# A change to a kernel

A Trainium2 kernel in raw Bass. Each change is traced through the code before it is run; then its result is given, and at the end why.

## The inputs

From the reference program:

~~~python
D_MODEL = 2048
BATCH = 1
SEQ = 256
DEPTH = 1
HEAD_DIM = 128
N_GDN_HEADS = 8
N_MOBA_HEADS = 8
GDN_WIDTH = N_GDN_HEADS * HEAD_DIM
MOBA_WIDTH = N_MOBA_HEADS * HEAD_DIM
MIX_WIDTH = GDN_WIDTH + MOBA_WIDTH
IN_PROJ_WIDTH = 4 * GDN_WIDTH + 2 * N_GDN_HEADS + 3 * MOBA_WIDTH
GDN_CONV = 4
GDN_CHUNK = 64
MOBA_BLOCK = 256
MOBA_TOPK = 3
MOBA_Q_CHUNK = 64
REL_BUCKETS = 32
REL_MAX_DIST = 128
MEM_LEN = 256
N_XATTN_HEADS = 4
XATTN_WIDTH = N_XATTN_HEADS * HEAD_DIM
D_FF = 5632
FFN_CONV = 3
EPS = 1e-6
NEG = -1e30
DEPTH_2 = 2
N_A_LAYERS = max(DEPTH_2 // 2, 1)
N_B_LAYERS = DEPTH_2 - N_A_LAYERS
SSM_EXPAND = 2
D_INNER = SSM_EXPAND * D_MODEL
SSM_HEAD_DIM = 64
SSM_HEADS = D_INNER // SSM_HEAD_DIM
SSM_GROUPS = 8
D_STATE = 128
D_CONV = 4
CHUNK = 128
GN = SSM_GROUPS * D_STATE
CONV_DIM = D_INNER + 2 * GN
D_IN_PROJ = D_INNER + CONV_DIM + SSM_HEADS
ATT_HEAD_DIM = 64
ATT_HEADS = D_MODEL // ATT_HEAD_DIM
KV_HEADS = 4
Q_PER_KV = ATT_HEADS // KV_HEADS
WINDOW = 128
def setup_inputs(seed=0):
    out = dict(first_inputs(seed))
    for name, value in second_inputs(seed + 1).items():
        if name != "x":
            out[name + "_2"] = value
    return out
def setup_inputs(seed=0):
    import zlib
    import numpy as np
    out = dict(_drawn_inputs(seed))
    spreads = {}
    factors = {'gdn_norm_g': 7.437,
     'moba_norm_g': 4.18,
     'xattn_norm_g': 8.0,
     'mem_norm_g': 8.0,
     'ffn_norm_g': 4.477,
     'ffn_conv_b': 6.281,
     'a_conv_b_2': 6.036,
     'a_d_2': 2.733,
     'a_norm_w_2': 64.003,
     'kv_b_2': 8.0,
     'b_q_bias_2': 194.851,
     'b_sinks_2': 36.624}
    for name, (base, spread) in spreads.items():
        noise = np.random.default_rng([zlib.crc32(name.encode()), seed]).standard_normal(out[name].shape)
        drawn = base * np.exp(spread * noise) if base else spread * noise
        out[name] = __import__('jax').numpy.asarray(drawn.astype(out[name].dtype))
    for name, factor in factors.items():
        out[name] = (out[name] * factor).astype(out[name].dtype)
    return out
~~~

## The kernel

This version passes the check below. Parts that the changes do not touch are left out, as marked.

~~~python
import math
from collections import deque
from contextlib import ExitStack
import concourse.bass as bass
from concourse import mybir
import numpy as np
F32 = mybir.dt.float32
F32R = mybir.dt.float32r
I32 = mybir.dt.int32
ACT = mybir.ActivationFunctionType
ALU = mybir.AluOpType
AX = mybir.AxisListType
P = 128
S = 256
# ... lines 15 to 76 left out
    def up(self, *event, also=None, frees=None):
        self.n += 1
        self.at[event] = self.n
        if also is not None:
            self.at[also] = self.n
        if frees is not None:
            self.freed[frees] = (self.name, self.n)
        return self.handle, 1
# ... lines 85 to 88 left out
    def of(self, *event):
        return self.handle, self.counts[self.name][event] if self.counts else 1
class Line:
    def __init__(self, engine):
        self.engine, self.seen = engine, {}
    def wait_ge(self, handle, count):
        if self.seen.get(handle.num, 0) < count:
            self.seen[handle.num] = count
            self.engine.wait_ge(handle, count)
GDN = [None, None, "sq", ["sums", "eg"], None, ["rows", "tv"], None, ["kk", "tt"], None, "l0", None, "a1", "b1", "a2", "b2", "a3", "b3", "a4", "b4",
       "a5", "b5", "a6", "b6", "v0", "st", "xx", "v1", "o", "ns", None, "nr", "lo"]
ATT = ["tb", ["lg", "v"], "sm", "sn", None, "bk", "pv", "ns", "nr", "lo"]
XAT = ["lg", "sn", None, "tr", "o"]
SSM = ["u0", ["cb", "x0", "x1", "ds"], None, ["st", "l0"], "u1", ["yo", "ec", "y0"], None, None, "l1", None, "y1", "sq", None,
       None, "ns", None, "nr", "lo"]
SWA = [None, "rope", None, "lg", "sm", "sn", None, None, None, "bk", None, "pv", "lo"]
GAPS = (1, 2, 1, 2, 2)
BANKS = {
    ("gdn", "sums"): ("S", "D"), ("gdn", "eg"): ("E",), ("gdn", "rows"): ("Q", "K", "B"), ("gdn", "tv"): ("V",), ("gdn", "tt"): ("T",),
    ("gdn", "kk"): ("A", "C"), ("gdn", "l0"): ("0",), ("gdn", "v0"): ("v0",), ("gdn", "st"): ("st",),
    ("gdn", "xx"): ("xx",), ("gdn", "v1"): ("v1",), ("gdn", "o"): ("o",), ("gdn", "ns"): ("ns",),
    ("gdn", "nr"): ("nr",),
    ("att", "v"): ("v",), ("att", "lg"): ("l0", "l1"), ("att", "bk"): ("k0", "k1"), ("att", "pv"): ("o",),
    ("att", "ns"): ("ns",), ("att", "nr"): ("nr",),
    ("xat", "lg"): ("l",), ("xat", "tr"): ("t",), ("xat", "o"): ("o",),
    ("ssm", "cb"): ("c",), ("ssm", "x0"): ("x0",), ("ssm", "x1"): ("x1",), ("ssm", "ds"): ("d",),
    ("ssm", "st"): ("s",), ("ssm", "ec"): ("e",), ("ssm", "yo"): ("y",), ("ssm", "l0"): ("l00", "l01"), ("ssm", "y0"): ("y0",),
    ("ssm", "l1"): ("l10", "l11"), ("ssm", "y1"): ("y1",), ("ssm", "ns"): ("ns",), ("ssm", "nr"): ("nr",),
# ... lines 117 to 123 stand in the diff
    BANKS["gdn", f"a{l}"] = ("a",) if l == 1 else ("a", "t")
    BANKS["gdn", f"b{l}"] = ("b",)
class Plan:
    def __init__(self):
        self.steps, self.products, self.chunks = [], {}, []
        self.bank, self.before = {}, {}
        self.ring = deque(range(3, 8))
        self.held = {i: None for i in range(8)}
        self.evacs, self.small, self.turn = deque(), deque(), 0
        self.issued = self.split = self.used = 0
        self.late = True
        self.convs = self.gates = self.big = 0
        self.bigs = []
# ... lines 137 to 142 stand in the diff
            self.ring.append(i)
        self.bank[label], self.before[label] = i, self.held[i]
        self.held[i] = label
    def step(self, kind, *what):
        for b in BANKS.get((kind, what[1] if kind == "ln" else what[-1] if what else None), ()):
            self.give_bank((kind, *what, b))
        self.steps.append((kind, *what))
    def slot(self):
        self.turn += 1
        for _ in range(len(self.small)):
            task, names, gap, due = self.small.popleft()
            if self.turn < due:
                self.small.append((task, names, gap, due))
                continue
            for name in names[0] if isinstance(names[0], list) else [names[0]]:
                if name is not None:
                    self.step(*task, *(name if isinstance(name, tuple) else (name,)))
            if names[1:]:
                self.small.append((task, names[1:], gap, self.turn + gap))
        for _ in range(len(self.evacs)):
            key, names = self.evacs.popleft()
            if names[0] is not None:
                self.step(names[0], key)
            if names[1:]:
                self.evacs.append((key, names[1:]))
    def begin(self, task, names, gap=1, first=1):
        self.small.append((task, names, gap, self.turn + first))
# ... lines 170 to 174 left out
    def pump(self, upto):
        while self.split < upto:
            while self.issued < self.split + RAW - 1:
                self.step("issue", self.issued)
                self.issued += 1
            self.step("split", self.split)
            self.split += 1
            while self.issued < self.split + RAW - 1:
                self.step("issue", self.issued)
                self.issued += 1
    def use(self, chunk):
        i = self.used
        self.used += 1
        self.chunks.append(chunk)
        self.pump(i + AHEAD + (not self.late))
        return i
    def more(self, i):
        if self.late:
            self.pump(i + 1 + AHEAD)
    def product(self, key, name, m, src, kt, evac, parts=None, **more):
        parts = parts or [(k, min(k + CK, kt)) for k in range(0, kt, CK)]
        p = self.products[key] = dict(name=name, m=m, src=src, kt=kt, evac=evac, at=0, **more)
        self.number(key, p)
        for k0, k1 in parts:
            i = self.use((name, m, k0, k1, 1))
            if k1 - k0 > 4:
                self.step("half", key, i, k0, k0 + 4, k0, False)
                self.slot()
                self.more(i)
                self.step("half", key, i, k0 + 4, k1, k0, True)
            else:
                self.step("half", key, i, k0, k1, k0, True)
# ... lines 207 to 220 left out
    def evac(self, key, p):
# ... lines 222 to 224 left out
        self.step("evac", key)
        self.low_parts()
        if p["evac"] == "up":
            self.lows.append(("lowup", key[1]))
        v = VERSION.get(key[:-1])
        if v is not None:
            self.lows.append(("xlow", v, key[-1]))
        layer = LAYER.get(key[:-1])
        if layer is not None and 0 < key[-1] < 15:
            self.lows.append(("lnsq", layer, key[-1]))
        if p["evac"] in ("conv", "gate"):
            self.evacs.append((key, [None, "convA", "gateA", "cB"] if p["evac"] == "conv" else [None, "gateA", "cB"]))
        if p["evac"] == "kv" and key[1] > 3:
            self.begin(("kvt", key[1]), ["t"], 1, 2)
        if p["evac"] == "bkv":
            if key[1] < 2:
                self.begin(("kd", key[1]), [None, "rope"])
            else:
                self.begin(("vd", key[1]), [None, None, None, None, "t"])
    def low_parts(self):
        for what in self.lows:
            self.step(*what)
        self.lows = []
    def ln(self, layer):
# ... lines 249 to 255 stand in the diff
    def three(self, keys, name, src, evac):
        for m, key in enumerate(keys):
            self.products[key] = dict(name=name, m=m, src=src, kt=16, evac=evac, at=0)
            self.number(key, self.products[key])
        first = self.used
        for k0 in (0, CK):
            self.chunks += [(name, m, k0, k0 + CK, 1) for m in range(3)]
# ... lines 263 to 271 stand in the diff
                self.step("half", key, i, k1, k1 + 4, k1 // CK * CK, k1 % CK > 0)
                if k1 % CK:
                    self.pump(i + 5)
                if k1 < 8:
                    self.step("ln", 0, "pair", 2 + k1 // 4 * 3 + n)
                if k1 == 12:
                    self.evac(key, self.products[key])
                self.slot()
    def pair(self, name, m, src, kt):
        i = self.use((name, m, 0, kt, 2))
        bank, prior = self.big % 3, self.bigs[-3]
        for j in range(2):
            key = ("xo", m + j)
            self.products[key] = dict(name=name, m=m + j, src=src, kt=kt, evac="pair", at=j * kt, bank=bank, prior=prior, col=j * S)
            self.step("half", key, i, 0, kt, 0, j == 1)
        self.bigs.append(key)
        self.big += 1
        self.step("two", m)
        self.low_parts()
        self.lows += [("xlow", 2, m), ("xlow", 2, m + 1)]
        self.slot()
    def project(self, key, name, places, kt, parts=None, part=0):
        for m in range(16):
            self.product((key, part, m), name, part * 16 + m, places, kt, "res", parts=parts)
        self.low_parts()
    def norm(self, v, gap=1, first=2):
        self.begin(("norm", v), ["sums", "rows"], gap, first)
# ... lines 299 to 301 left out
SMALL = {
    "gdn": ("sums", "eg", "rows", "tv", "kk", "tt", "l0", "v0", "st", "xx", "v1", "o", "ns", "nr"), "att": ("lg", "v", "bk", "pv", "ns", "nr"),
    "xat": ("lg", "tr", "o"), "ssm": ("cb", "x0", "x1", "ds", "st", "ec", "l0", "l1", "yo", "y0", "y1", "ns", "nr"),
    "swa": ("lg", "bk", "pv"), "norm": ("sums", "rows"), "mem": ("tok", "rows"), "time": ("t",), "mid": ("s",), "toep": ("t",),
    "ba": ("p", "b"), "kvt": ("t",), "vd": ("t",),
}
def small(step):
    kind, name = step[0], step[-1]
# ... lines 310 to 312 left out
def opened(steps):
    places, here, run, last = set(), None, 0, None
    for step in [*steps, ("dt",)]:
        if small(step):
# ... lines 317 to 319 left out
            here, run, last = None, 0, step
        elif step[0] == "half":
            key, k0, k1 = step[1], step[3], step[4]
# ... lines 323 to 328 left out
def make_plan():
    q = Plan()
    q.step("start")
    q.issued = 4
    for k in range(16):
        if k in (4, 10):
            q.step("split", k // 6)
        q.step("xsplit", k)
    for i in range(8):
        if i in (2, 6):
            q.step("split", 2 + i // 6)
        q.step("xsquare", i)
    q.split = 4
    q.held_back = []
    q.begin(("norm", 0), ["sums", "rows"], 2, 7)
    for pr in range(4):
        for nm, base in (("q", 0), ("k", 8), ("v", 16)):
            for j in range(2):
                q.product(("g" + nm, pr, j), "w_in", base + 2 * pr + j, 0, 16, "conv", K=4, cw="gdn_cw", ci=base + 2 * pr + j)
                if pr == 0 and nm == "k" and j == 0:
# ... lines 349 to 352 left out
                    q.give_bank(("ba", "p"))
                    q.step("ba", q.use(("w_ba", 0, 0, 2, 1)), "p")
                    q.begin(("ba",), ["b", "t", "e", "r", "l", "g"])
                if pr == 0 and nm == "v" and j == 1:
                    q.begin(("toep",), ["t", None, None, "copies"])
# ... lines 358 to 377 left out
    for what in ("B", 14), ("B", 15), ("L", 14), ("L", 15):
        q.step("mem", *what)
# ... lines 380 to 408 left out
    for kk in range(0, 16, 8):
        i = q.use(("w_dt", 0, kk, kk + 8, 1))
        for k in (kk, kk + 4):
            q.step("dt", i, k, kk)
# ... lines 413 to 444 left out
    for j in range(8):
        q.step("ln", 1, "pair", j)
    q.step("finish")
    n = len(q.chunks)
    q.steps = [s for s in q.steps if s[0] not in ("issue", "split") or s[1] < n + (s[0] == "split")]
# ... lines 450 to 471 left out
def program(nc, d, out, plan, counts, released):
# ... lines 473 to 512 left out
    def T1(i):
        return t1s[:, i, :]
# ... lines 515 to 526 left out
    def bank(*label):
        return banks[plan.bank[label]]
# ... lines 529 to 535 left out
    pe_prod, pe_chunk, pe_norm, pe_ba, pe_toep = (signal("pe_" + n) for n in ("prod", "chunk", "norm", "ba", "toep"))
    pe_gdn, pe_att, pe_mem, pe_xat, pe_dt, pe_ssm, pe_kv, pe_swa, pe_ln = (
        signal("pe_" + n) for n in ("gdn", "att", "mem", "xat", "dt", "ssm", "kv", "swa", "ln"))
    act_w, act_x, act_sq, act_cv, act_os, act_ba, act_toep = (
        signal("act_" + n) for n in ("w", "x", "sq", "cv", "os", "ba", "toep"))
    act_gdn, act_att, act_mem, act_xat, act_dt, act_ssm, act_rot, act_kv, act_swa, act_ln, act_res = (
        signal("act_" + n) for n in ("gdn", "att", "mem", "xat", "dt", "ssm", "rot", "kv", "swa", "ln", "res"))
    dve_w, dve_x, dve_ev, dve_cv, dve_os, dve_ba, dve_norm = (
        signal("dve_" + n) for n in ("w", "x", "ev", "cv", "os", "ba", "norm"))
    dve_gdn, dve_att, dve_mem, dve_xat, dve_dt, dve_ssm, dve_rot, dve_kv, dve_swa, dve_ln = (
# ... lines 546 to 549 left out
    def emptied(label):
        before = plan.before[label]
# ... lines 552 to 555 left out
    def x_last(v):
        return plan.last_of[v]
    conv_keys = [k for k, p in plan.products.items() if p["evac"] == "conv"]
    gate_keys = [k for k, p in plan.products.items() if p["evac"] in ("conv", "gate")]
    def chunk_n(i):
        name, m, k0, k1, nm = plan.chunks[i]
# ... lines 562 to 566 left out
    def places_of(key):
        return plan.products[key]["src"]
# ... lines 569 to 595 left out
    def moving(key, k):
        src = plan.products[key]["src"]
# ... lines 598 to 624 left out
    def tensor(pe):
# ... lines 626 to 643 left out
        def in_two(to, weights, x, first):
            mm(to[:, 0:P], weights, x[:, 0:P], start=first, stop=False)
            mm(to[:, P:S], weights, x[:, P:S], start=False, stop=False)
        def half_of(key, i, k0, k1, c0, last):
            p = plan.products[key]
# ... lines 649 to 655 left out
            for k in range(k0, k1):
# ... lines 657 to 664 left out
                if (key, k) in plan.opened:
# ... lines 666 to 674 left out
        def ba(*what):
            if what[-1] == "p":
                i = what[0]
                to = free(("ba", "p"))[0:16, 0:S]
# ... lines 679 to 687 left out
                m.then_inc(*pe_prod.up("ba", also=("chunk", i)))
            elif what[-1] == "b":
                to = free(("ba", "b", "t"))
# ... lines 691 to 693 left out
        def toep(name):
# ... lines 695 to 698 left out
            to = free(("toep", "t", "t"))
# ... lines 700 to 1020 left out
        def mid(layer, *name):
            if name[0] == "s":
                to = free(("mid", layer, "s", "s"))
                w.wait_ge(*pool_acc.of("mid", layer, 15))
                mm(to[:, 0:S], ones, ACC[:, :], start=True, stop=True).then_inc(
                    *pe_ln.up("mid", layer))
        def ln(layer, name, m=None):
            if name == "stat":
                last, squares, square = XT[:, 15, :], T1(6), T1(3)
                to = free(("ln", layer, name, "m"))
                w.wait_ge(*pool_acc.of("ln", layer, 14))
                mm(to[:, 0:S], ones, ACC[:, :], start=True, stop=False)
                w.wait_ge(*dve_ev.of(("bo", 1, 15) if layer else ("so", 3, 15)))
                mm(to[:, 0:S], ones, last, start=False, stop=True).then_inc(*pe_ln.up("mean", layer))
                to = free(("ln", layer, name, "k"))
                for c in range(2):
                    mm(to[:, c:c + 1], ACC[:, quarter(c)], ones[:, 0:1], start=True, stop=False)
                    mm(to[:, c:c + 1], last[:, quarter(c)], ones[:, 0:1], start=False, stop=True)
                w.wait_ge(*dve_ln.of("sqs", layer, 14))
                w.wait_ge(*act_ln.of("sq", layer, 15))
                for c in range(2):
                    mm(to[:, 2 + c:3 + c], squares[:, quarter(c)], ones[:, 0:1], start=True, stop=False)
                    m = mm(to[:, 2 + c:3 + c], square[:, quarter(c)], ones[:, 0:1], start=False, stop=True)
                m.then_inc(*pe_ln.up("cols", layer))
            elif name == "sub":
                to = free(("ln", layer, name, m, "c"))
                w.wait_ge(*dve_ln.of("mu", layer))
                for j in range(2):
# ... lines 1049 to 1055 stand in the diff
        def vd(m, name):
            to = free(("vd", m, "t", "t"))
            w.wait_ge(*dve_ev.of(("bkv", m)))
            transposed(to, [T1(m)[:, 0:P], T1(m)[:, P:S]]).then_inc(*pe_kv.up("b", m))
        def swa(ti, name):
            kv = ti // 4
            q2 = T1(6 + ti % 2)
            lg, pt = (T2(1 + 4 * (ti % 4)), T2(2 + 4 * (ti % 4))), (T2(3 + 4 * (ti % 4)), T2(4 + 4 * (ti % 4)))
            if name == "lg":
                w.wait_ge(*pool_swa.of("q2", ti))
                w.wait_ge(*ld_kd[kv].of(1))
                for h in range(2):
                    hs = slice(64 * h, 64 * h + 64)
                    to = free(("swa", ti, "lg", f"l{h}"))
                    mm(to[:, 0:P], q2[hs, 0:P], KM[hs, kv, 0:P], start=True, stop=True)
                    mm(to[:, P:3 * P], q2[hs, P:S], KM[hs, kv, :], start=True, stop=True).then_inc(
                        *pe_swa.up("lg", ti, h))
            elif name == "bk":
                for h in range(2):
                    to = free(("swa", ti, "bk", f"k{h}"))
                    w.wait_ge(*(act_swa if h else dve_swa).of("sn", ti, h))
                    transposed(to, [lg[h][:, quarter(i)] for i in range(3)]).then_inc(*pe_swa.up("bk", ti, h))
            elif name == "pv":
                to = free(("swa", ti, "pv", "o"))
                w.wait_ge(*act_swa.of("pt", ti, 1))
                w.wait_ge(*act_kv.of("b", 3))
                for h in range(2):
                    o = to[64 * h:64 * h + 64, 0:S]
                    vc = slice(64 * (kv % 2), 64 * (kv % 2) + 64)
                    mm(o, VM[:, kv // 2, 0, vc], pt[h][:, 0:S], start=True, stop=False)
                    m = mm(o[:, P:S], VM[:, kv // 2, 1, vc], pt[h][:, S:3 * P], start=False, stop=True)
                m.then_inc(*pe_swa.up("o", ti))
        does = {"half": half_of, "ba": ba, "toep": toep, "norm": norm, "gdn": gdn, "att": att, "mem": mem,
                "kvt": kvt, "xat": xat, "dt": dt, "time": time, "ssm": ssm, "mid": mid, "ln": ln, "vd": vd, "swa": swa}
        for kind, *what in plan.steps:
            if kind in does:
                does[kind](*what)
    @block.scalar
# ... lines 1094 to 1101 stand in the diff
                w.wait_ge(*pe_prod.of("chunk", i - HL))
            act.activation(WH[:, s, 0:n], WR[:, r, 0:n], ACT.Copy).then_inc(*act_w.up(i))
        def x_high(v, k):
            if v:
                w.wait_ge(*pe_prod.of(x_last(v - 1)))
            act.activation(XH[:, k, :], XT[:, k, :], ACT.Copy, scale=pc(SPLIT_G[v], k)).then_inc(*act_x.up(v, k))
        def square_place(v, k):
            return T1(9 if k == 15 else 4 + k % 2)
        def x_square(v, k):
            if 2 <= k < 15:
                w.wait_ge(*pool_acc.of(v, k - 2))
            if k == 15:
                w.wait_ge(*(pe_norm.of("sums", 1) if v > 1 else pe_ba.of("b")))
            act.activation(square_place(v, k), XT[:, k, :], ACT.Square).then_inc(*act_sq.up(v, k))
        def xsplit(k):
            w.wait_ge(*ld_par.of("par"))
            w.wait_ge(*ld_x[k // 4].of(0))
            x_high(0, k)
        def xsquare(i):
            act.activation(h2(T2(8 + i)), XT[:, 2 * i:2 * i + 2, :], ACT.Square).then_inc(*act_sq.up(0, i))
        def store(stage, i, source):
            reader = os_reader(stage, i)
            if reader:
                w.wait_ge(*pe_prod.of(reader))
            act.activation(OS(os_place(stage, i))[0], source, ACT.Copy).then_inc(*act_os.up(stage, i))
        def ba(*what):
            name = what[-1]
            beta, sb_, sc = SM(0), SM(11), SM(12)
            if name == "t":
                to = bank("ba", "b", "t")[:, 0:2 * P].rearrange("p (c x) -> p x c", c=2)
# ... lines 1132 to 1143 left out
        def toep(name):
# ... lines 1145 to 1147 left out
            act.activation(T2(17)[0:8, 0:384], bank("toep", "t", "t")[0:8, 0:384], ACT.Copy).then_inc(
                *act_toep.up("t", frees=("toep", "t", "t")))
        def conv_a(key):
            p = plan.products[key]
# ... lines 1152 to 1158 left out
            if key[0][0] == "g":
                act.activation(y, b[:, at], ACT.Copy, scale=tap).then_inc(*act_cv.up("y", key))
# ... lines 1161 to 1169 left out
        def gate_a(key):
            p = plan.products[key]
# ... lines 1172 to 1178 left out
        def gdn(pr, name):
# ... lines 1180 to 1195 left out
            elif name[0] == "a":
# ... lines 1197 to 1200 left out
                act.activation(blocks(pm, l, 0), packed(from_bank(name, "a")[:, 0:S], l), ACT.Copy).then_inc(
                    *act_gdn.up("pm", pr, l, frees=("gdn", pr, name, "a")))
                if l > 1:
                    w.wait_ge(*pe_gdn.of("t", pr, l - 1))
                    act.activation(blocks(T2(TT), l - 1, 1), blocks(from_bank(name, "t")[:, :], l - 1, 1),
                                   ACT.Copy).then_inc(*act_gdn.up("TT", pr, l - 1, frees=("gdn", pr, name, "t")))
            elif name in ("v0", "st", "v1"):
# ... lines 1208 to 1211 left out
                act.activation(place, from_bank(name, name)[:, 0:S], ACT.Copy).then_inc(
# ... lines 1213 to 1220 left out
        def att(pr, name):
            q, k, v, vt, *lg = (T2(i) for i in SETS[pr % 2])
            if name == "v":
# ... lines 1224 to 1229 left out
                act.activation(vt, bank("att", pr, "v", "v")[:, :], ACT.Copy).then_inc(
# ... lines 1231 to 1239 left out
            elif name == "sn":
                m = SM(14 + 2 * (pr % 2) + 1)
                w.wait_ge(*dve_att.of("inv", pr, 1))
                act.activation(lg[1][:, 0:P], lg[1][:, 0:P], ACT.Copy, scale=m[:, 8:9])
                act.activation(lg[1][:, P:3 * P], lg[1][:, P:3 * P], ACT.Copy, scale=m[:, 9:10]).then_inc(
                    *act_att.up("sn", pr, 1))
            elif name == "bk":
                w.wait_ge(*pe_att.of("lg", pr, 1))
                for j, pt in enumerate((q, k)):
                    w.wait_ge(*pe_att.of("bk", pr, j))
                    act.activation(pt[:, 0:384], bank("att", pr, "bk", f"k{j}")[:, 0:384], ACT.Copy).then_inc(
# ... lines 1251 to 1258 left out
        def mem(*what):
# ... lines 1260 to 1267 left out
            if name == "B":
# ... lines 1269 to 1272 left out
                act.activation(OS(MPLACE[k])[0], mem_tile(k), ACT.Copy, scale=pc("mem_g", k)).then_inc(
                    *act_os.up("mem", k))
        def kvt(m, name):
            w.wait_ge(*pe_kv.of("x", m))
            act.activation(VM[:, m - 4, :, :].rearrange("p a b -> p (a b)"), bank("kvt", m, "t", "t")[:, 0:S],
                           ACT.Copy).then_inc(*act_kv.up("x", m, frees=("kvt", m, "t", "t")))
        def xat(h, name):
# ... lines 1280 to 1286 left out
            elif name == "tr":
                w.wait_ge(*pe_xat.of("tr", h))
                act.activation(T2(4 + h), bank("xat", h, "tr", "t")[:, :], ACT.Copy).then_inc(
# ... lines 1290 to 1311 left out
        def evac(key):
# ... lines 1313 to 1321 left out
            if key[0] == "wg":
# ... lines 1323 to 1326 left out
                act.activation(T1(8), banks[plan.products[key]["bank"]][:, 0:S], ACT.Tanh, scale=0.5).then_inc(
# ... lines 1328 to 1339 left out
        def ssm(g, name):
# ... lines 1341 to 1347 left out
            elif name == "st":
                w.wait_ge(*pe_ssm.of("st", g))
                act.activation(T2(XSC), bank("ssm", g, "st", "s")[:, :], ACT.Copy).then_inc(
# ... lines 1351 to 1359 left out
            elif name == "yo":
                if g:
                    w.wait_ge(*dve_os.of("ssm", 4 * g - 1))
                for i in range(4):
                    y = T2(YY[i // 2])[:, half(i % 2)]
                    w.wait_ge(*pool_ssm.of("d", g, i))
                    act.activation(y, (xs0, xs1)[i // 2][:, half(i % 2)], ACT.Copy, scale=SM(14 + i)[:, 0:1]).then_inc(
# ... lines 1367 to 1371 left out
                    w.wait_ge(*pe_ssm.of("ns", g - 1))
                for c in range(2):
                    w.wait_ge(*pe_ssm.of("l", g, name[1], c))
                    act.activation(T2(GU[c]), bank("ssm", g, name, f"{name}{c}")[:, :], ACT.Exp).then_inc(
                        *act_ssm.up("gu", g, name[1], c, frees=("ssm", g, name, f"{name}{c}")))
            elif name == "sq":
                w.wait_ge(*pe_ssm.of("y", g, 1))
                for hq in range(2):
                    w.wait_ge(*dve_ssm.of("y3", g, hq))
                    act.activation(T2(GU[hq]), T2(YY[hq]), ACT.Square).then_inc(*act_ssm.up("sq", g, hq))
            elif name == "nr":
                for i in range(4):
                    w.wait_ge(*dve_ssm.of("y4", g, i))
                    store("ssm", 4 * g + i, T2(YY[i // 2])[:, half(i % 2)])
        def rot(name):
            if name[0] == "s":
                which = int(name[1])
                w.wait_ge(*dve_rot.of("c", which))
                act.activation(turned[:, half(which)], turned[:, half(which)], ACT.Sin).then_inc(*act_rot.up(which))
        def ln_square(layer, key):
            m = key[-1]
            w.wait_ge(*dve_ev.of(key))
            if m == 0:
                w.wait_ge(*dve_os.of(*(("swa", 15) if layer else ("ssm", 31))))
            if m > 3:
# ... lines 1397 to 1407 stand in the diff
                bias = pc("ln_b", 16 * layer + m)
                w.wait_ge(*dve_ln.of("b", layer, m))
                if layer or m % 2:
                    act.activation(XT[:, m, :], XT[:, m, :], ACT.Identity, bias=bias).then_inc(*act_ln.up("x", layer, m))
                if layer == 0:
                    w.wait_ge(*pe_prod.of(x_last(3)))
                    if m % 2:
                        w.wait_ge(*act_ln.of("x", 0, m))
                        act.activation(XH[:, m, :], XT[:, m, :], ACT.Copy).then_inc(*act_x.up(4, m))
                    else:
                        act.activation(XH[:, m, :], XT[:, m, :], ACT.Identity, bias=bias).then_inc(*act_x.up(4, m))
        def mid(layer, *name):
            if name[0] == "x":
                m = name[1]
                w.wait_ge(*(pool_x if m % 2 else dve_x).of(4, m))
                if m % 2:
                    act.activation(XT[:, m, :], XT[:, m, :], ACT.Copy, scale=ALPHA).then_inc(*act_res.up("x4", m))
                else:
                    w.wait_ge(*pool_ln.of("b2"))
                    act.activation(XT[:, m, :], XT[:, m, :], ACT.Identity, scale=ALPHA, bias=SM(22)[:, m:m + 1]).then_inc(
                        *act_res.up("x4", m))
        def vd(m, name):
            w.wait_ge(*pe_kv.of("b", m))
            w.wait_ge(*pe_ssm.of("l", 7, "1", 1))
            act.activation(VM[:, m - 2, :, :].rearrange("p a b -> p (a b)"), bank("vd", m, "t", "t")[:, 0:S],
                           ACT.Copy).then_inc(*act_kv.up("b", m, frees=("vd", m, "t", "t")))
        def swa(ti, name):
            lg, pt = (T2(1 + 4 * (ti % 4)), T2(2 + 4 * (ti % 4))), (T2(3 + 4 * (ti % 4)), T2(4 + 4 * (ti % 4)))
            if name == "sm":
                for h in range(2):
                    m = SM(2 * (ti % 4) + h)
                    w.wait_ge(*dve_swa.of("neg", ti, h))
                    act.activation(lg[h][:, 0:P], lg[h][:, 0:P], ACT.Exp, bias=m[:, 2:3], accum_out=m[:, 4:5]).then_inc(
                        *act_swa.up("e0", ti, h))
                    act.activation(lg[h][:, P:3 * P], lg[h][:, P:3 * P], ACT.Exp, bias=m[:, 3:4],
                                   accum_out=m[:, 5:6]).then_inc(*act_swa.up("e1", ti, h))
                    act.activation(m[:, 6:8], m[:, 2:4], ACT.Exp, bias=pc("sinks", 2 * ti + h)).then_inc(
                        *act_swa.up("e2", ti, h))
            elif name == "sn":
                m = SM(2 * (ti % 4) + 1)
                w.wait_ge(*dve_swa.of("inv", ti, 1))
                act.activation(lg[1][:, 0:P], lg[1][:, 0:P], ACT.Copy, scale=m[:, 8:9])
                act.activation(lg[1][:, P:3 * P], lg[1][:, P:3 * P], ACT.Copy, scale=m[:, 9:10]).then_inc(
                    *act_swa.up("sn", ti, 1))
            elif name == "bk":
                if ti > 3:
                    w.wait_ge(*pe_swa.of("o", ti - 4))
                for h in range(2):
                    w.wait_ge(*pe_swa.of("bk", ti, h))
                    act.activation(pt[h][:, 0:384], bank("swa", ti, "bk", f"k{h}")[:, 0:384], ACT.Copy).then_inc(
                        *act_swa.up("pt", ti, h, frees=("swa", ti, "bk", f"k{h}")))
# ... lines 1459 to 1465 stand in the diff
            if kind in does:
                does[kind](*what)
    @block.vector
    def vector(dve):
        w = Line(dve)
        def split(i):
            if i:
                low(i - 1)
        def low(i):
            n, r, s = chunk_n(i), i % RAW, i % HL
            w.wait_ge(*act_w.of(i))
            dve.tensor_tensor(WL[:, s, 0:n], WR[:, r, 0:n], WH[:, s, 0:n].bitcast(F32), ALU.subtract).then_inc(
                *dve_w.up(i))
        def x_low(v, k):
            w.wait_ge(*act_x.of(v, k))
            dve.scalar_tensor_tensor(XL[:, k, :], XT[:, k, :], pc(SPLIT_G[v], k), XH[:, k, :].bitcast(F32),
                                     ALU.mult, ALU.subtract).then_inc(*dve_x.up(v, k))
        def xsplit(k):
            w.wait_ge(*ld_par.of("par"))
            x_low(0, k)
        def store(stage, i, source):
            w.wait_ge(*act_os.of(stage, i))
            h, l = OS(os_place(stage, i))
            dve.tensor_tensor(l, source, h.bitcast(F32), ALU.subtract).then_inc(*dve_os.up(stage, i))
# ... lines 1490 to 1504 left out
        def ba(*what):
# ... lines 1506 to 1509 left out
            if name == "b":
                w.wait_ge(*dve_norm.of("rb", 0))
                w.wait_ge(*pe_prod.of("ba"))
                b1 = T1(9)
                dve.tensor_tensor(b1[0:16, :], bank("ba", "p")[0:16, 0:S], RB[0:16, :], ALU.mult).then_inc(
                    *dve_ba.up("b1", frees=("ba", "p")))
            elif name == "t":
                to = bank("ba", "b", "t")[:, 0:2 * P].rearrange("p (c x) -> p x c", c=2)
                w.wait_ge(*act_ba.of("beta"))
                dve.tensor_scalar(beta, beta, 0.5, 0.5, ALU.mult, ALU.add).then_inc(*dve_ba.up("beta"))
                dve.tensor_tensor(hc(sa), to[:, 8:16, :], bc(pc("dt_b", 0, 8), 2), ALU.add).then_inc(
                    *dve_ba.up("dt", frees=("ba", "b", "t")))
# ... lines 1522 to 1529 left out
        def xsquare(i):
# ... lines 1531 to 1550 left out
        def conv_a(key):
            p = plan.products[key]
# ... lines 1553 to 1561 left out
        def conv_b(key):
            n = plan.products[key]["n"]
# ... lines 1564 to 1587 left out
        def centred(name, part, m):
            layer = 0 if name == "so" else 1
            w.wait_ge(*dve_ln.of("mid", layer))
            w.wait_ge(*pool_acc.of("mid", layer, 15))
            dve.tensor_tensor(XT[:, m, :], XT[:, m, :], RB[:, :] if layer else T1(7), ALU.subtract).then_inc(
                *dve_ln.up("mid", layer, m))
        def evac(key):
            p = plan.products[key]
# ... lines 1596 to 1620 left out
            elif kind == "res":
# ... lines 1622 to 1633 left out
                elif name == "so":
                    if key[1] == 0:
                        w.wait_ge(*dve_dt.of("x3", m))
                    elif key[1] == 1:
                        w.wait_ge(*dve_ln.of("mid", 0, m))
                    else:
                        w.wait_ge(*dve_ev.of(("so", key[1] - 1, m)))
                elif key[1] == 0:
                    w.wait_ge(*dve_ln.of("mid", 1, m))
# ... lines 1643 to 1664 left out
            elif kind == "bkv":
                m = key[1]
                w.wait_ge(*pe_ln.of("cols", 0))
# ... lines 1668 to 1682 left out
        def two(m):
# ... lines 1684 to 1689 left out
            dve.tensor_tensor(pair, pair, h2(banks[plan.products["xo", m]["bank"]][:, :]), ALU.add).then_inc(
# ... lines 1691 to 1703 left out
                dve.tensor_scalar(SM(GB)[:, 0:8], from_bank("S")[:, 0:8], 0.25, 1e-6, ALU.mult, ALU.add).then_inc(
                    *dve_gdn.up("ms", pr, frees=releases("S")))
# ... lines 1706 to 1717 left out
                dve.tensor_scalar(SM(B5)[:, 0:4], beta, 0.5, None, ALU.mult).then_inc(*dve_gdn.up("b5", pr))
# ... lines 1719 to 1877 left out
        def time(*what):
# ... lines 1879 to 1892 left out
            elif what[0] == "t":
# ... lines 1894 to 1901 left out
                dve.tensor_copy(rates[0].bitcast(F32R), steps).then_inc(*dve_dt.up("high"))
                w.wait_ge(*dve_dt.of("high"))
# ... lines 1904 to 1906 left out
                dve.tensor_scalar(ACC[:, :], RB[:, :], ALPHA, None, ALU.mult).then_inc(*dve_dt.up("rows"))
# ... lines 1908 to 2027 left out
        def ln_squares(layer, m):
            w.wait_ge(*act_ln.of("sq", layer, m))
            if m == 1:
                w.wait_ge(*(pe_swa.of("lg", 15, 1) if layer else pe_dt.of("t")))
            else:
                w.wait_ge(*dve_ln.of("sqs", layer, m - 1))
            dve.tensor_tensor(T1(6), T1(6) if m > 1 else T1(0), T1(m % 4), ALU.add).then_inc(*dve_ln.up("sqs", layer, m))
        def mid(layer, *name):
            mu = RB[:, :] if layer else T1(7)
            if name[0] == "s":
                w.wait_ge(*pe_ln.of("mid", layer))
                dve.tensor_scalar(mu, bank("mid", layer, "s", "s")[:, 0:S], 1.0 / 2048, None, ALU.mult).then_inc(
                    *dve_ln.up("mid", layer, frees=("mid", layer, "s", "s")))
        def ln(layer, name, j=None):
            mu = T1(7)
            def centred(m):
                pair = XT[:, m:m + 2, :]
                dve.tensor_tensor(pair, pair, rep(mu, 2), ALU.add).then_inc(*dve_ln.up("sub", layer, m))
            def x_low(m):
                w.wait_ge(*act_x.of(4, m))
                dve.scalar_tensor_tensor(XL[:, m, :], XT[:, m, :], pc("ln_b", m), XH[:, m, :].bitcast(F32), ALU.add,
                                         ALU.subtract).then_inc(*dve_x.up(4, m))
            if name == "stat":
                w.wait_ge(*pe_ln.of("mean", layer))
                if layer:
                    w.wait_ge(*pe_swa.of("lg", 15, 1))
                dve.tensor_scalar(mu, bank("ln", layer, "stat", "m")[:, 0:S], -1.0 / 2048, None, ALU.mult).then_inc(
                    *dve_ln.up("mu", layer, frees=("ln", layer, "stat", "m")))
                w.wait_ge(*pool_acc.of("ln", layer, 14))
                w.wait_ge(*act_ln.of("sq", layer, 15))
                w.wait_ge(*dve_ln.of("mu", layer))
                centred(0)
                w.wait_ge(*pe_ln.of("cols", layer))
                mean, var = SM(20)[:, 0:2], SM(20)[:, 2:4]
                dve.tensor_scalar(SM(20)[:, 0:4], bank("ln", layer, "stat", "k")[:, 0:4], 1.0 / 2048, None,
                                  ALU.mult).then_inc(*dve_ln.up("cols", layer, frees=("ln", layer, "stat", "k")))
                w.wait_ge(*dve_ln.of("cols", layer))
                dve.tensor_tensor(mean, mean, mean, ALU.mult).then_inc(*dve_ln.up("mean2", layer))
                w.wait_ge(*dve_ln.of("mean2", layer))
                dve.tensor_tensor(var, var, mean, ALU.subtract).then_inc(*dve_ln.up("var", layer))
                w.wait_ge(*dve_ln.of("var", layer))
                dve.tensor_scalar(var, var, 0.0, 1e-5, ALU.max, ALU.add).then_inc(*dve_ln.up("ms", layer))
                centred(2)
                centred(8)
# ... lines 2072 to 2089 stand in the diff
                    x_low(2 * j)
        def rope(source, *who):
            w.wait_ge(*act_rot.of(1))
            if len(rope_users) > 0:
                w.wait_ge(*pool_swa.of(*rope_users[-1]))
            rope_users.append(who)
            for a in range(0, P, 64):
                for i, o in ((a, a + 32), (a + 32, a)):
                    last = dve.tensor_tensor(T1(9)[o:o + 32, :], source[i:i + 32, :], turned[i:i + 32, 0:S], ALU.mult)
                    last.then_inc(*dve_swa.up("u", o, *who))
        rope_users = []
        def kd(m, name):
            w.wait_ge(*dve_ev.of(("bkv", m)))
            rope(T1(m), "k", m)
        def swa(ti, name):
            lg = T2(1 + 4 * (ti % 4)), T2(2 + 4 * (ti % 4))
            if name == "rope":
                w.wait_ge(*dve_ev.of(("wq", ti)))
                rope(T1(4 + ti % 2), "q2", ti)
            elif name == "lg":
                if ti > 3:
                    w.wait_ge(*pe_swa.of("bk", ti - 4, 1))
                else:
                    w.wait_ge(*pe_ln.of("cols", 0))
                for h in range(2):
# ... lines 2115 to 2140 left out
        does = {"split": split, "xsplit": xsplit, "xsquare": xsquare, "ba": ba, "norm": norm, "convA": conv_a, "cB": conv_b, "gdn": gdn,
                "att": att, "mem": mem, "xat": xat, "evac": evac, "two": two, "xlow": x_low, "lowup": store_up, "time": time, "ssm": ssm, "rot": rot, "mid": mid, "lnsq": ln_squares, "ln": ln,
                "kd": kd, "swa": swa}
        for kind, *what in plan.steps:
            if kind in does:
                does[kind](*what)
    @block.gpsimd
    def gpsimd(pool):
        w = Line(pool)
        mult, add = ALU.mult, ALU.add
# ... lines 2151 to 2160 left out
        def xsquare(i):
# ... lines 2162 to 2194 left out
        def add_mid(layer, m):
            w.wait_ge(*(act_res.of("x4", m) if layer else dve_ev.of(("so", 0, m))))
            if m == 0:
                w.wait_ge(*(pe_ln.of("cols", 0) if layer else dve_dt.of("x3", 15)))
# ... lines 2199 to 2205 left out
        def add_x(layer, key):
# ... lines 2207 to 2210 left out
            if m == 0:
                w.wait_ge(*pe_ln.of("mid", layer))
                pool.tensor_copy(ACC[:, :], XT[:, 0, :]).then_inc(*pool_acc.up("ln", layer, 0))
            else:
                w.wait_ge(*pool_acc.of("ln", layer, m - 1))
                pool.tensor_tensor(ACC[:, :], ACC[:, :], XT[:, m, :], add).then_inc(*pool_acc.up("ln", layer, m))
# ... lines 2217 to 2222 left out
        def evac(key):
            p = plan.products[key]
# ... lines 2225 to 2342 left out
                pool.tensor_tensor(T2(GU[0]), T2(GU[0]), T2(GU[1]), add).then_inc(*pool_ssm.up("both", g))
# ... lines 2344 to 2353 left out
        def ln(layer, name, j=None):
            def centred(layer, m):
                pair = XT[:, m:m + 2, :]
                pool.tensor_tensor(pair, pair, rep(T1(7), 2), add).then_inc(*pool_ln.up("sub", layer, m))
            if name == "stat":
# ... lines 2359 to 2361 left out
                w.wait_ge(*dve_ln.of("ms", layer))
                power(SM(21), SM(20)[:, 2:4], 2).then_inc(*pool_ln.up("r", layer))
                w.wait_ge(*dve_ln.of("mu", layer))
                w.wait_ge(*act_ln.of("sq", layer, 15))
# ... lines 2366 to 2386 left out
        def swa(ti, name):
            if name == "rope":
                w.wait_ge(*dve_ev.of(("wq", ti)))
                w.wait_ge(*(pe_swa.of("lg", ti - 2, 1) if ti > 1 else dve_ln.of("b", 0, 15)))
                rope(T1(4 + ti % 2), T1(6 + ti % 2), "q2", ti)
        does = {"xsquare": xsquare, "norm": norm, "evac": evac, "gdn": gdn, "att": att, "mem": mem,
                "two": two, "ssm": ssm, "mid": mid, "ln": ln, "kd": kd, "swa": swa}
        for kind, *what in plan.steps:
            if kind in does:
                does[kind](*what)
    @block.sync
    def sync(sp):
        w = Line(sp)
        def issue(i):
            name, m, k0, k1, nm = plan.chunks[i]
# ... lines 2402 to 2427 left out
        def toep(name):
# ... lines 2429 to 2435 left out
        def att(pr, name):
            if name == "tb":
                for j in range(2):
# ... lines 2439 to 2443 left out
                    sp.dma_start(T1(2 * (pr % 2) + j), d["toep"](2 * pr + j)).then_inc(*ld_tb[j].land(pr))
# ... lines 2445 to 2463 left out
        def finish():
            for j in range(8):
                w.wait_ge(*act_ln.of("x", 1, 2 * j + 1))
# ... lines 2467 to 2469 left out
        does = {"start": start, "issue": issue, "toep": toep, "att": att, "mem": mem, "kd": kd,
                "finish": finish}
        for kind, *what in plan.steps:
            if kind in does:
                does[kind](*what)
# ... lines 2475 to 2479 left out
def parts(w, n):
    return np.concatenate([tiles(x) for x in np.split(w, n, axis=0)])
# ... lines 2482 to 2489 left out
def lay(x):
# ... lines 2491 to 2496 left out
    ba = w_in[:, 4096:4112].reshape(16, P, 16).transpose(1, 0, 2)
    o["w_ba"] = np.ascontiguousarray(ba.reshape(1, P, 2, P))
# ... lines 2499 to 2529 left out
def kernel(**inputs):
# ... lines 2531 to 2533 left out
    plan = make_plan()
    def build(counts, released):
# ... lines 2536 to 2539 left out
        rows = nc.dram_tensor("rows", (P, 8 * 384), F32, kind="Internal")
        d["rows"] = rows.ap()
        d["toep"] = lambda h: bass.AP(rows, h * 384 + 127, [[8 * 384 - 1, P], [1, S]])
        out = nc.dram_tensor("out", (P, 16, S), F32, kind="ExternalOutput").ap()
        return nc, program(nc, d, out, plan, counts, released)
# ... lines 2545 to 2549 left out
~~~

## The check

Each version is built for the chip and then run in the instruction-level simulator with its race detector on. The run must end, and the outputs must be finite and agree with the reference within bounds. A version can fail by a data race, a semaphore race, a deadlock, NaN or inf, wrong values, a read of memory that it has not written, or a refusal by the build. The simulator fills memory that was never written with NaN and refuses most reads of bytes that still belong to an earlier tile.

## Change 1, to the kernel above

~~~diff
--- before.py
+++ after.py
@@ -117,7 +117,7 @@
     ("swa", "lg"): ("l0", "l1"), ("swa", "bk"): ("k0", "k1"), ("swa", "pv"): ("o",),
     ("norm", "sums"): ("s",), ("norm", "rows"): ("r",), ("toep", "t"): ("t",), ("ba", "b"): ("t",),
     ("mem", "tok"): ("t",), ("mem", "rows"): ("r",), ("kvt", "t"): ("t",), ("time", "t"): ("t",),
-    ("vd", "t"): ("t",), ("ln", "stat"): ("m", "k"), ("ln", "sub"): ("c",), ("ln", "rows"): ("r",), ("ln", "more"): ("r",),
+    ("vd", "t"): ("t",), ("ln", "stat"): ("m", "k"), ("ln", "sub"): ("c",), ("ln", "rows"): ("r",),
     ("mid", "s"): ("s",),
 }
 for l in range(1, 7):
@@ -137,6 +137,7 @@
         self.held_back = None
         self.lows = []
         self.last_of = {}
+        self.later = None
     def give_bank(self, label, keep=False):
         i = self.ring.popleft()
         if not keep:
@@ -249,7 +250,6 @@
         self.step("ln", layer, "stat")
         self.step("ln", layer, "sub", 4)
         self.step("ln", layer, "rows")
-        self.step("ln", layer, "more")
         self.step("ln", layer, "sub", 6)
         if layer:
             self.step("ln", layer, "sub", 14)
@@ -263,9 +263,11 @@
         self.used += 6
         self.pump(first + 3)
         self.ln(0)
+        self.later = first + 3
         self.pump(first + 4)
         for j in range(2):
             self.step("ln", 0, "pair", j)
+        self.step("high", self.later)
         for k1 in range(0, 16, 4):
             for n, key in enumerate(keys):
                 i = first + 3 * (k1 // CK) + n
@@ -1049,7 +1051,7 @@
                     mm(to[:, half(j)], ident, XT[:, m + j, :], start=True, stop=False)
                     last = mm(to[:, half(j)], ident, T1(7), start=False, stop=True)
                 last.then_inc(*pe_ln.up("sub", layer, m))
-            elif name in ("rows", "more"):
+            elif name == "rows":
                 to = free(("ln", layer, name, "r"))
                 w.wait_ge(*pool_ln.of("r", layer))
                 rows(to, SM(21), 2).then_inc(*pe_ln.up(name, layer))
@@ -1094,8 +1096,9 @@
     def scalar(act):
         w = Line(act)
         def split(i):
-            if i == len(plan.chunks):
-                return
+            if i not in (plan.later, len(plan.chunks)):
+                high(i)
+        def high(i):
             n, r, s = chunk_n(i), i % RAW, i % HL
             w.wait_ge(*ld_raw[r].of(i))
             if i >= HL:
@@ -1397,11 +1400,11 @@
                 w.wait_ge(*dve_ln.of("sqs", layer, max(m - 4, 1)))
             act.activation(T1(m % 4), XT[:, m, :], ACT.Square).then_inc(*act_ln.up("sq", layer, m))
         def ln(layer, name, j=None):
-            if name == "more":
-                w.wait_ge(*pe_ln.of("more", layer))
+            if name == "rows":
+                w.wait_ge(*pe_ln.of("rows", layer))
                 w.wait_ge(*(pool_swa.of("q2", 15) if layer else act_rot.of(1)))
-                act.activation(T1(9), bank("ln", layer, "more", "r")[:, 0:S], ACT.Copy).then_inc(
-                    *act_ln.up("more", layer, frees=("ln", layer, "more", "r")))
+                act.activation(T1(9), bank("ln", layer, "rows", "r")[:, 0:S], ACT.Copy).then_inc(
+                    *act_ln.up("rows", layer))
             if name != "pair":
                 return
             for m in (2 * j, 2 * j + 1):
@@ -1459,7 +1462,7 @@
             elif name == "pv":
                 w.wait_ge(*dve_swa.of("o", ti))
                 store("swa", ti, T1(ti % 4))
-        does = {"split": split, "xsplit": xsplit, "xsquare": xsquare, "ba": ba, "toep": toep,
+        does = {"split": split, "high": high, "xsplit": xsplit, "xsquare": xsquare, "ba": ba, "toep": toep,
                 "convA": conv_a, "gateA": gate_a, "gdn": gdn, "att": att, "mem": mem, "kvt": kvt, "xat": xat,
                 "evac": evac, "two": two, "time": time, "ssm": ssm, "rot": rot, "mid": mid, "ln": ln, "vd": vd, "swa": swa}
         for kind, *what in plan.steps:
@@ -2072,18 +2075,17 @@
             elif name == "pair":
                 w.wait_ge(*pe_ln.of("rows", layer))
                 rstd = bank("ln", layer, "rows", "r")[:, 0:S]
-                if j > 1:
-                    w.wait_ge(*act_ln.of("more", layer))
-                    rstd = T1(9)
                 for m in (2 * j, 2 * j + 1):
                     if 2 * j in ((4, 6, 14) if layer else (4, 6)):
                         w.wait_ge(*pe_ln.of("sub", layer, 2 * j))
+                        w.wait_ge(*act_ln.of("rows", layer))
+                        rstd = T1(9)
                         x, frees = bank("ln", layer, "sub", 2 * j, "c")[:, half(m % 2)], ("ln", layer, "sub", 2 * j, "c")
                     else:
                         w.wait_ge(*(pool_ln if 2 * j in (10, 12) else dve_ln).of("sub", layer, 2 * j))
                         x, frees = XT[:, m, :], ("ln", layer, "rows", "r")
                     dve.scalar_tensor_tensor(XT[:, m, :], x, pc("ln_g", 16 * layer + m), rstd, ALU.mult, ALU.mult).then_inc(
-                        *dve_ln.up("b", layer, m, frees=frees if m in ((3, 5, 7, 15) if layer else (3, 5, 7)) else None))
+                        *dve_ln.up("b", layer, m, frees=frees if m in ((5, 7, 15) if layer else (5, 7, 15)) else None))
                 if j == 5 and layer == 0:
                     centred(14)
                 if layer == 0:
~~~

### Trace

1. The diff in order.
- BANKS: `("ln", "more")` is dropped, so each ln layer takes one ring bank fewer.
- Plan: `self.later = None` is added.
- `Plan.ln`: the step `more` is removed.
- `three`: `self.later = first + 3`, and a step `("high", self.later)` after pairs 0 and 1.
- PE `ln`: only `rows` writes the reciprocal-deviation rows.
- ACT `split`: it skips `plan.later`, and `high` holds the old body.
- ACT `ln`: the copy to T1(9) now reads the `rows` bank, signals `act_ln` "rows", and frees nothing.
- ACT `does`: gains `high`.
- DVE `pair`: T1(9) is used only where x is in a `sub` bank, and in layer 0 the frees move from m=3 to m=15, while layer 1 drops m=3.

2. Is chunk first+3 still converted exactly once on ACT, before its low part? After `pump(first + 3)` the splits through first+2 are in the plan, and `pump(first + 4)` emits split first+3. ACT skips that one. DVE `split(first+3)` runs `low(first+2)`, whose `act_w` event was emitted earlier. Then come pairs 0 and 1, then `high(first+3)`. The next DVE low, of first+3, comes with split first+4, emitted by `self.pump(i + 5)` at k1=4, n=0, after `high` in the plan. The `act_w` counts stay in chunk order: first+2, first+3, first+4. AHEAD is not printed, so an earlier emission cannot be excluded, but the explicit pumps suggest none.

3. Can the delayed `high` deadlock? Before it, ACT runs pairs 0 and 1, which wait `dve_ln.of("b", layer, m)`. DVE reaches those after `low(first+2)`, which needs only the earlier ACT conversion. Halves of k1=0 use chunks first to first+2. No printed wait leads from pair 0 or 1 back to chunk first+3. The raw slot is also safe in index terms: issues after split first+3 stop at first+2+RAW, which reuses the slot of first+2. The filter on `q.steps` removes only issue and split steps, so `high` survives.

4. T1(9): who writes it before the reads? ACT writes it after `pe_ln.of("rows", layer)` and after `act_rot.of(1)` or `pool_swa.of("q2", 15)`. DVE reads it for j=2 and 3, and for j=7 in layer 1, each after `w.wait_ge(*act_ln.of("rows", layer))`. The later DVE `rope` writes to T1(9) follow these reads on a strict FIFO queue and also follow the `act_ln` wait, so the ACT write precedes them.

5. Legality of inputs. For 2j in (4, 6) and, in layer 1, 14, x is in a PSUM bank and rstd is T1(9) in SBUF: one PSUM tensor input. For the other pairs x is XT and rstd is the PSUM bank, again one.

6. Bank lifetimes. Layer 0 takes m, k, sub 4, rows, sub 6: five labels on a five-bank ring. Rows is freed at m=15, in pair 7, step k1=4, n=2. `three` evacuates only at k1=12, so the products it starts cannot demand ring banks before that. The release is a DVE event only; does it cover the ACT read? DVE waited for `act_ln` "rows" at j=2, before m=15, so yes. In layer 1 the labels are m, k, sub 4, rows, sub 6, sub 14; the sixth takes the bank of m, freed by the `mu` instruction. At m=15 `frees` is the sub 14 label, so layer 1 rows is never freed, but no printed label after it wants that bank.

7. Removed waits. The old pair code waited for `act_ln` "more" from j=2 on. The new waits occur at j=2, 3, and 7 in layer 1; pairs 4 to 6 read the bank in DVE order after j=2. No value is lost there.

8. The shared bank. After the change two engines read one bank. ACT:
`act.activation(T1(9), bank("ln", layer, "rows", "r")[:, 0:S], ACT.Copy)`, held by `pe_ln.of("rows", layer)` and one older event. DVE pair 0:
`rstd = bank("ln", layer, "rows", "r")[:, 0:S]`, held by the same `pe_ln` count. Is there an order between them? For j=0 and 1 the DVE branch takes `else`, which waits only `dve_ln.of("sub", layer, 2 * j)`. The `act_ln` "rows" wait first occurs at j=2. In the other direction, ACT waits for no DVE `b` event before its copy; those waits come in the later `pair` step. So the reads for m=0 to 3 and the ACT copy are unordered.

9. How likely is the overlap? In layer 0 one increment from PE can release both engines. Each streams 256 fp32 columns over all 128 partitions of the same bank, hence all four quadrants. DVE has m=0, 1, 2, 3 back to back, all reading the bank, so a small delay of ACT still lands inside that span. Layer 1 repeats the pattern.

10. Does read against read count? The Trainium skill's page on PSUM says that any two of TensorE, ScalarE and VectorE touching one bank and quadrant at once raise a collision, a ScalarE read with a VectorE read included, and that colliding reads can return wrong data. The earlier code avoided it by having PE write the same rows to a second bank, `more`, which ACT alone read before signalling DVE. Elsewhere `ba` orders its two readers: DVE waits `act_ba.of("beta")` before reading the bank that ACT reads. If the detector flagged only pairs that include a write, this overlap would go unreported, since both accesses are reads and the values are stable.

11. Weighing. The releases, T1(9) and the ring order all close on printed lines, and the moved conversion does but for AHEAD, which is not printed. What remains is the unordered ACT and DVE access to the `rows` bank in pairs 0 and 1, met first in layer 0. The forecast is a PSUM bank conflict, reported as a data race; the main doubt is whether the detector counts two reads.

Verdict before the run: it fails with a data race (chance of passing: 40 in 100).

### Result

The version failed with a data race.

~~~text
PsumBankConflict: PSUM bank conflict (core 0): Activation READ(b5) and the earlier DVE READ(b5) both use PSUM bank 5, partitions 0-31, and nothing orders them: the earlier instruction is DVE instruction #2249 and engine Activation is only synchronized with DVE instructions through #2244.
Prior Instruction I-32410 : DVE TensorScalarPtr out=[dt.float32@XT_set+256:[[4096, 128], [1, 256]]] in=[dt.float32@XT_set+256:[[4096, 128], [1, 256]], dt.float32@par_set+81:[[792, 128], [1, 1]], dt.float32@b5_set:[[512, 128], [1, 256]]] op0=AluOpType.mult reverse0=False op1=AluOpType.mult reverse1=False apply_transpose=False is_tensor_scalar_addr=False is_scalar_tensor_tensor=True is_tensor_tensor_scan=False negate_second_output=False  update:S[dve_ln]++1
Current Instruction I-26774 : ACT Activation wait:S[act_rot]>=2 out=[dt.float32@t1s_set+2304:[[2560, 128], [1, 256]]] in=[dt.float32@b5_set:[[512, 128], [1, 256]], 0, 1, 0] func=ActivationFunctionType.Copy  update:S[act_ln]++1
~~~

## Trying a fix

Step 8 found this: bank 5 is the rows bank, read by ACT into T1(9) (t1s+2304) and by DVE for m=1 (XT+256, #2249). ACT is synchronized only through #2244. DVE must wait for the copy before pair 0; later pairs also read the bank, so copy-first is the workable order.

~~~diff
--- before.py
+++ after.py
@@ -2075,4 +2075,5 @@
             elif name == "pair":
                 w.wait_ge(*pe_ln.of("rows", layer))
+                w.wait_ge(*act_ln.of("rows", layer))
                 rstd = bank("ln", layer, "rows", "r")[:, 0:S]
                 for m in (2 * j, 2 * j + 1):
~~~

Every DVE read of the rows bank, in both layers, now follows the ACT copy, so the two reads cannot overlap. The copy precedes the pair steps in ACT's queue and its printed waits need no `b` event, so no cycle appears. The remaining risk is a fault hidden behind this one: the shifted bank ring, the later release at m=15, or the moved `high` conversion, whose helper code is partly left out. Chance of passing: 85 in 100.

The patched version passed the check.

The run confirms that the wait before pair 0 clears the conflict; the patched version was not run on a chip. It cures the fault and keeps the dropped bank and the moved `high`. That later pairs also read the bank does not make copy-first the only workable order. Pairs from j=2 on already followed the copy. By the printed lines the copy could instead wait for the last read before it, `b` of m=1 in layer 0 and of m=3 in layer 1. In layer 0 a wait for m=3 would deadlock, because `x_low(0)` waits for ACT's pair 0, which follows the copy.

## Why change 1 failed

The deciding rule is on the Trainium skill's page on PSUM: two engines in one bank and quadrant collide, two reads included. On a chip an actual overlap raises `PSUM_COLLISION` (status 1004) and can return wrong data. Before the change the `("ln", "more")` bank, which ACT alone read, kept the readers apart, so the late DVE wait at j=2 had only T1(9) to protect.

The trace in hindsight. Step 8 decided it, with step 10 supplying the rule.

Step 8 is false in "the reads for m=0 to 3 and the ACT copy are unordered" for layer 0. There DVE ends each of these pairs with `x_low(2 * j)`, which waits `act_x.of(4, m)`. ACT raises that after its copy on a strict FIFO queue, so only m=0 and 1 are unordered. All four are unordered in layer 1.

Step 9 is false for layer 0 in "m=0, 1, 2, 3 back to back": that wait follows m=1.

The result settles step 10's doubt: the detector does count two reads. Step 2 left AHEAD open; the patched version keeps the moved `high`, the single bank and the release at m=15, and it passes the check with them.

To carry over. When a change drops a duplicate PSUM bank so that ScalarE and VectorE read the same quadrants of one bank, look for a wait, direct or through a chain such as `x_low`, that orders the two reads against each other; a shared wait on the TensorE write is not one.
